# A change to a kernel

A Trainium2 kernel in raw Bass. Each change is traced through the code before it is run; then its result is given, and at the end why.

## The inputs

From the reference program:

~~~python
D_MODEL = 1024
BATCH = 1
SEQ = 512
DEPTH = 1
DEC_BATCH = 8
DEC_SEQ = 4
PAST_LEN = 4096
PAGE_SIZE = 128
N_META = 16
EPS = 1e-6
GDN_HEADS = 8
GDN_DK = 64
GDN_DV = 64
CONV_W = 4
GDN_CHUNK = 64
MLA_HEADS = 8
MLA_D_NOPE = 64
MLA_D_ROPE = 32
MLA_D_V = 64
Q_LORA = 384
KV_LORA = 256
ROPE_THETA = 10000.0
Q_BLOCK = 128
D_FF = 4 * D_MODEL
GDN_QK_W = GDN_HEADS * GDN_DK
GDN_V_W = GDN_HEADS * GDN_DV
CONV_CH = 2 * GDN_QK_W + GDN_V_W
MLA_V_W = MLA_HEADS * MLA_D_V
MIX_WIDTH = GDN_V_W + MLA_V_W
IN_SIZES = (CONV_CH, GDN_V_W, GDN_HEADS, GDN_HEADS, Q_LORA, KV_LORA, MLA_D_ROPE)
IN_COLS = CONV_CH + GDN_V_W + 2 * GDN_HEADS + Q_LORA + KV_LORA + MLA_D_ROPE
MLA_SCALE = (MLA_D_NOPE + MLA_D_ROPE) ** -0.5
kernel_name = 'hymba_gdn_mla_step'
_drawn_inputs = setup_inputs
def setup_inputs(seed: int = 0) -> dict:
    key = jax.random.key(seed)
    ks = jax.random.split(key, 24)
    f32 = jnp.float32
    n_pages = PAST_LEN // PAGE_SIZE
    n_used = DEC_BATCH * n_pages
    n_pool = (5 * n_used) // 4
    def nrm(k, shape, scale):
        return jax.random.normal(k, shape, f32) * scale
    def gain(k, shape):
        return 1.0 + 0.1 * jax.random.normal(k, shape, f32)
    page_table = jax.random.permutation(ks[6], n_pool)[:n_used].reshape(DEC_BATCH, n_pages).astype(jnp.int32)
    dt = jnp.exp(jax.random.uniform(ks[10], (DEPTH, GDN_HEADS), f32, math.log(1e-3), math.log(1e-1)))
    dt_bias = dt + jnp.log(-jnp.expm1(-dt))
    a_log = jnp.log(jax.random.uniform(ks[9], (DEPTH, GDN_HEADS), f32, 1.0, 16.0))
    return {
        'x_prompt': nrm(ks[0], (BATCH, SEQ, D_MODEL), 1.0),
        'x_sample': nrm(ks[1], (DEC_BATCH, DEC_SEQ, D_MODEL), 1.0),
        'cache_latent': nrm(ks[2], (DEPTH, n_pool, PAGE_SIZE, KV_LORA), 1.0),
        'cache_krope': nrm(ks[3], (DEPTH, n_pool, PAGE_SIZE, MLA_D_ROPE), 1.0),
        'state_conv': nrm(ks[4], (DEPTH, DEC_BATCH, CONV_W - 1, CONV_CH), 1.0),
        'state_ssm': nrm(ks[5], (DEPTH, DEC_BATCH, GDN_HEADS, GDN_DK, GDN_DV), GDN_DK ** -0.5),
        'page_table': page_table,
        'meta_tokens': nrm(ks[7], (N_META, D_MODEL), 1.0),
        'norm_mix_g': gain(ks[8], (DEPTH, D_MODEL)),
        'w_in': nrm(ks[11], (DEPTH, D_MODEL, IN_COLS), D_MODEL ** -0.5),
        'conv_w': nrm(ks[12], (DEPTH, CONV_W, CONV_CH), CONV_W ** -0.5),
        'a_log': a_log,
        'dt_bias': dt_bias,
        'gdn_norm_g': gain(ks[13], (DEPTH, GDN_DV)),
        'q_norm_g': gain(ks[14], (DEPTH, Q_LORA)),
        'w_q_b': nrm(ks[15], (DEPTH, Q_LORA, MLA_HEADS, MLA_D_NOPE + MLA_D_ROPE), Q_LORA ** -0.5),
        'kv_norm_g': gain(ks[16], (DEPTH, KV_LORA)),
        'w_kv_b': nrm(ks[17], (DEPTH, KV_LORA, MLA_HEADS, MLA_D_NOPE + MLA_D_V), KV_LORA ** -0.5),
        'w_out': nrm(ks[18], (DEPTH, MIX_WIDTH, D_MODEL), MIX_WIDTH ** -0.5),
        'norm_mlp_g': gain(ks[19], (DEPTH, D_MODEL)),
        'w_up': nrm(ks[20], (DEPTH, D_MODEL, D_FF), D_MODEL ** -0.5),
        'w_down': nrm(ks[21], (DEPTH, D_FF, D_MODEL), D_FF ** -0.5),
        'final_norm_g': gain(ks[22], (D_MODEL,)),
    }
def setup_inputs(seed=0):
    import zlib
    import numpy as np
    out = dict(_drawn_inputs(seed))
    spreads = {}
    factors = {'cache_latent': 3.067, 'cache_krope': 5.683, 'q_norm_g': 5.974}
    for name, (base, spread) in spreads.items():
        noise = np.random.default_rng([zlib.crc32(name.encode()), seed]).standard_normal(out[name].shape)
        drawn = base * np.exp(spread * noise) if base else spread * noise
        out[name] = jnp.asarray(drawn.astype(out[name].dtype))
    for name, factor in factors.items():
        out[name] = (out[name] * factor).astype(out[name].dtype)
    return out
~~~

## The kernel

This version passes the check below. Parts that the changes do not touch are left out, as marked.

~~~python
from contextlib import ExitStack
import numpy as np
import concourse.bass as bass
from concourse import mybir
F32 = mybir.dt.float32
F32R = mybir.dt.float32r
I32 = mybir.dt.int32
ALU = mybir.AluOpType
ACT = mybir.ActivationFunctionType
AX_ = mybir.AxisListType.X
P = 128
DM = 1024
DT = DM // P
NP = 528
BS, TS = 8, 4
NS = BS * TS
T = NP + NS
META = 16
SEQ = 512
HALVES = [(0, 288), (288, 272)]
H = 8
DK = 64
CH = 16
NU = T // CH
NUP = NP // CH
PAIRS = H // 2
EPS = 1e-6
DN, DR = 64, 32
KV = 256
# ... lines 30 to 34 left out
WC = 256
# ... lines 36 to 38 left out
def shape_constants():
# ... lines 40 to 52 left out
    c["m_lower"] = same & (j[None, None] < t[:, None, None])
# ... lines 54 to 57 left out
    c["bmask"] = t[:, None] // TS == np.arange(4)[None]
    c["causal"] = np.where(row[None] <= row[:, None], 0.0, NEG)
    b4, tt = row // 32, row % TS
    kb, kt = np.arange(NS) // TS, np.arange(NS) % TS
    c["newmask"] = np.stack([np.where((kb[None] == g * 4 + b4[:, None]) & (kt[None] <= tt[:, None]), 0.0, NEG)
                             for g in range(2)], 1)
    pos = np.concatenate([np.arange(NP), np.tile(PAGE * NPAGE + np.arange(TS), BS)]).astype(np.float32)
    inv = (np.float32(10000.0) ** (-np.arange(DR // 2, dtype=np.float32) / np.float32(DR // 2))).astype(np.float32)
    ang = (pos[None] * inv[:, None]).astype(np.float32).astype(np.float64)
    cos, sin = np.cos(ang), np.sin(ang)
    c["rope"] = np.concatenate([cos, cos, -sin, sin] * 2, 0)
# ... lines 69 to 75 left out
    reset[0:NP:CH] = 0
    reset[NP::TS] = 0
# ... lines 78 to 81 left out
    at, where = 0, {}
# ... lines 83 to 88 left out
VEC = {}
for _name, _n in (("g_mlp", 8), ("g_q", 3), ("g_kv", 2), ("conv_w", 48), ("g_gdn", 1),
                  ("a_log", 1), ("dt_bias", 1)):
    VEC[_name] = (sum(n for _, n in VEC.values()), _n)
NVEC = sum(n for _, n in VEC.values())
def build(nc, big_at, row_at, a):
# ... lines 95 to 99 left out
    DVE_STEP = steps_in_order("norms_inverted a_abs gates beta_negated rl_diff decay_diff or_sum or_normed "
                              "ql_copied q_padded q_split")
    limit = nc.sbuf_usable_end
    def put(name, shape, dt, at):
        size = int(np.prod(shape[1:])) * 4
        assert at + size <= limit, (name, at + size, limit)
        return nc.alloc_sbuf_tensor_at(name, shape, dt, offset=at), at + (size + 31 & ~31)
    at = nc.sbuf_base + 31 & ~31
    nbig = sum(n for _, n in big_at.values())
    nrow = sum(n for _, n in row_at.values())
    HT, at = put("HT", [P, DT, T], F32, at)
    x_at = at
    XH, at = put("XH", [P, DT, T], F32R, at)
    XL, at = put("XL", [P, DT, T], F32R, at)
# ... lines 114 to 118 left out
    WH, WL = [None, None], [None, None]
    WH[0], at = put("WH0", [P, DT, WC], F32R, at)
# ... lines 121 to 126 stand in the diff
    TMP, at = put("TMP", [P, 2, T], F32, at)
    RSTD, at = put("RSTD", [P, T], F32, at)
    EPST, at = put("EPST", [P, 1], F32, at)
# ... lines 130 to 132 left out
    MIXT, _ = put("MIXT", [P, DT, T], F32, r0)
    XS = [put(f"XS{i}", [P, DM], F32, r0 + i * DM * 4)[0] for i in range(2)]
    GM, at = put("GM", [P, DM], F32, r0 + 2 * DM * 4)
    XR, _ = put("XR", [P, 2, 5], F32, at)
    VBD, r2 = put("VBD", [P, PAIRS, NU, 2, CH], F32, r1)
    XN, _ = put("XN", [P, 5, DM], F32, r2)
    ZG, r3 = put("ZG", [P, PAIRS, T], F32, r2)
    LATT, at = put("LATT", [P, 2, T], F32, r3)
    KROPE, at = put("KROPE", [P, T], F32, at)
    spec_at = at
    SPEC, at = put("SPEC", [P, T], F32, at)
    CQ, at = put("CQ", [P, 3, T], F32, at)
    TAIL, r4 = put("TAIL", [P, 12, 48], F32, at)
    XP, CV = [None, None], [None, None]
    XPW = 3 + NP + BS * 7
# ... lines 148 to 151 left out
    CSN, at = put("CSN", [BS * 3, 12 * P], F32, at)
    CST3, conv_end = put("CST3", [P, 12, BS * 3], F32, at)
    CONVO, _ = put("CONVO", [48, 12 * P], F32, raw_at)
    LNAT, _ = put("LNAT", [P, 5, KV + DR], F32, raw_at + DT * WC * 4)
    at = r4
    AX, ATX, P1, TI, KDX, VB = [], [], [], [], [], []
    for i in range(2):
        for name, held, shape in (("AX", AX, [P, 2, P]), ("ATX", ATX, [P, P]), ("P1_", P1, [P, P]),
                                  ("TI", TI, [P, P]), ("KDX", KDX, [P, P]), ("VB", VB, [P, DK])):
            t, at = put(f"{name}{i}", shape, F32, at)
            held.append(t)
    AB2, at = put("AB2", [P, 2, P], F32, at)
    AB4, at = put("AB4", [P, 2, P], F32, at)
    B8, at = put("B8", [P, P], F32, at)
    P2, at = put("P2", [P, P], F32, at)
    P4, at = put("P4", [P, P], F32, at)
    YB, at = put("YB", [P, DK], F32, at)
    VNX, at = put("VNX", [P, PAIRS, DK], F32, at)
    VNC, at = put("VNC", [P, DK], F32, at)
    OS, at = put("OS", [P, DK], F32, at)
    SD, at = put("SD", [P, PAIRS, DK], F32, at)
    ST, at = put("ST", [P, PAIRS, DK], F32, at)
    gdn_end = at
    ROWS, at = put("ROWS", [H, nrow], F32, r4)
    SCR, at = put("SCR", [H, T], F32, at)
# ... lines 177 to 182 stand in the diff
    KBD, _ = put("KBD", [P, PAIRS, NU, 2, CH], F32, x_at)
    QBD, _ = put("QBD", [P, PAIRS, NU, 2, CH], F32, x_at + DT * T * 4)
    GW, _ = put("GW", [P, 2, NU, CH], F32, tmp_at)
    SS, at = put("SS", [P, PAIRS, BS, DK], F32, w_at)
    OR, at = put("OR", [P, NU + 1, DK], F32, at)
    W1, at = put("W1", [P, 4, DK], F32, at)
# ... lines 189 to 200 stand in the diff
    assert at <= r2
    PT[0], at = put("PT0", [P, 5, P], F32, r2)
    PT[1], at = put("PT1", [P, 5, P], F32, at)
    SMX, at = put("SMX", [P, 3, 4], F32, at)
    KRN4, at = put("KRN4", [P, NS], F32, at)
    CNEW, at = put("CNEW", [NS, KV], F32, at)
    OLT, at = put("OLT", [P, 2, 2, P], F32, at)
    assert at <= r3
    WQ, at = put("WQ", [P, 3, H, P], F32, raw_at)
    WKB, at = put("WKB", [P, 2, H * DN], F32, at)
    assert at <= w_at
    KRN, PE_, PTE = [], [], []
    at = r4
    for i in range(2):
        for name, held, shape in (("KRN", KRN, [P, 4, 4, DR]), ("PE", PE_, [P, 512]), ("PTE", PTE, [P, 4, P])):
            t, at = put(f"{name}{i}", shape, F32, at)
            held.append(t)
    ACC, at = put("ACC", [P, 2, KV], F32, at)
    SME, at = put("SME", [P, 2, 4], F32, at)
# ... lines 220 to 225 stand in the diff
    CN = [put(f"CN{i}", [P, 4, 4, KV + DR], F32, cn_at)[0] for i, cn_at in enumerate((w_at, x_at + 4 * 4 * (KV + DR) * 4, r1))]
    QH, at = put("QH", [P, 2, 9, P], F32R, x_at)
    QLO, at = put("QLO", [P, 2, 9, P], F32R, at)
    at = w_at + 4 * 4 * (KV + DR) * 4
    WKBT, _ = put("WKBT", [DN, H, KV], F32, at)
    CTH, CTL = [], []
    for i in range(4):
        if i == 3:
            assert at <= w_at + 4 * DT * WC * 4
            at = raw_at + 2048
        t, at = put(f"CTH{i}", [P, 512], F32R, at)
        CTH.append(t)
        t, at = put(f"CTL{i}", [P, 512], F32R, at)
        CTL.append(t)
    assert at <= raw_at + DT * WC * 4
    CT_BANKS = (0, 1, 2, 7)
    NH, at = put("NH", [P, DT, T], F32R, r1)
    NL, at = put("NL", [P, DT, T], F32R, at)
# ... lines 244 to 247 left out
    YO, _ = put("YO", [P, 5, DM], F32, r1)
    GF, at = put("GF", [P, DM], F32, r0)
# ... lines 250 to 256 stand in the diff
        made = {}
        def sem(name):
            if name not in made:
                made[name] = ctx.enter_context(nc.semaphore(name))
            return made[name]
        def ps(name, shape, dt=F32):
            return ctx.enter_context(nc.psum_tensor(name, shape, dt))
        PS = ps("PS", [P, 8, 512])
        def cst(name):
            o, n = big_at[name]
            return CST[:, o:o + n]
        def vecs(name, k=0, rows=P):
            o, _ = VEC[name]
            return VECS[0:rows, o + k:o + k + 1]
        class Chain:
            def __init__(self, eng, name):
                self.eng, self.sem, self.n = eng, sem(name), 0
            def __call__(self, ins):
                self.n += 1
                ins.then_inc(self.sem, 1)
# ... lines 277 to 280 left out
        def load_pages(eng, kind, i0, slot, b, signal):
            _, pages = nc.values_load_multi_w_load_instructions(
# ... lines 283 to 288 left out
        ident, ones = cst("ident"), cst("ones")
        headmask = cst("headmask")
        block = ctx.enter_context(nc.Block())
        @block.sync
        def _(sp):
# ... lines 294 to 319 left out
            for i in range(5):
                n = min(P, NP - P * i)
                store(a["lat_p"][P * i:P * i + n, :], LNAT[0:n, i, 0:KV])
                store(a["kr_p"][P * i:P * i + n, :], LNAT[0:n, i, KV:KV + DR])
            store(a["lat_s"], LNAT[16:48, 4, 0:KV])
            store(a["kr_s"], LNAT[16:48, 4, KV:KV + DR])
# ... lines 326 to 330 left out
            sp.dma_start(WQ[:, :, :, :], a["wq"]).then_inc(sem("wq_in"), 16)
# ... lines 332 to 374 left out
        def _(pe):
# ... lines 376 to 409 left out
            def spread_norm(i):
                pe.wait_ge(sem("rows_in"), 16)
                pe.wait_ge(sem("dve_step"), DVE_STEP["norms_inverted"])
# ... lines 413 to 418 left out
            def gates_to_columns():
                pe.wait_ge(sem("rows_in"), 16)
                pe.wait_ge(sem("dve_step"), DVE_STEP["gates"])
# ... lines 422 to 489 left out
            for i, (src, banks) in enumerate(((BROW[:, 1, :], (2, 3)), (SCR[:, :], (4, 5)))):
                if i == 0:
                    pe.wait_ge(sem("p_copied"), 22)
                else:
                    pe.wait_ge(sem("qk_normed"), 8)
                    pe.wait_ge(sem("dve_step"), DVE_STEP["beta_negated"])
                for (c, n), b in zip(HALVES, banks):
# ... lines 497 to 510 left out
            for i in range(5):
# ... lines 512 to 516 left out
                pe.transpose(PS[0:n, 4 + i % 2, KV:KV + DR], KROPE[0:DR, P * i:P * i + n],
                             ident[0:DR, 0:DR]).then_inc(sem("lat_t"), 1)
# ... lines 519 to 552 left out
            def kv(u):
                if u >= 1:
                    pe.wait_ge(sem("kv_copied"), u)
                for p in range(PAIRS):
                    rows = slice(32 * p, 32 * p + 32)
                    pe.matmul(PS[rows, 3, 0:P], KBD[:, p, u, :, :], ident, start=True, stop=True)
# ... lines 559 to 564 stand in the diff
                last.then_inc(sem("ks_mm"), 1)
                if u >= 1:
                    pe.wait_ge(sem("or_done"), u)
                for p in range(PAIRS):
                    last = pe.matmul(PS[32 * p:32 * p + 32, 7, 0:width], QBD[:, p, u, :, :], state(p), start=True,
                                     stop=True)
                last.then_inc(sem("qs_mm"), 1)
# ... lines 572 to 578 stand in the diff
                pe.wait_ge(sem("atx_done"), u + 1)
                pe.matmul(PS[:, 7, 256:256 + DK], ATX[u % 2][:, :], VNC[:, :], start=True, stop=True)\
                  .then_inc(sem("a_mm"), 1)
            pe.wait_ge(sem("compact"), 3)
            pe.wait_ge(sem("lat_rows"), 5)
# ... lines 584 to 589 stand in the diff
                    pe.wait_ge(sem("qbd_done"), PAIRS)
# ... lines 591 to 601 stand in the diff
                s4(u + 1)
            pe.wait_ge(sem("ss_in"), 16)
            for g in range(2):
# ... lines 605 to 609 left out
                c1(u, lambda p: SS[:, p, 4 * g:4 * g + 4, :], 4 * DK)
# ... lines 611 to 625 left out
            def gdn_transposes(banks):
                for b in banks:
                    for q in range(4 * b, min(4 * b + 4, 18)):
# ... lines 629 to 659 stand in the diff
                last.then_inc(sem("pe_step"), 1)
            def new_scores(g):
                if g == 0:
                    pe.wait_ge(sem("dve_step"), DVE_STEP["q_padded"])
# ... lines 664 to 667 left out
                for u in range(8):
                    pe.matmul(PS[:, 7, 0:NS], QF[:, g, u, :], LATT[:, u % 2, NP:T], start=(u == 0), stop=False)
                pe.matmul(PS[:, 7, 0:NS], QRF[:, g, :], KRN4[:, :], start=False, stop=True).then_inc(sem("new_sc"), 1)
# ... lines 671 to 673 left out
            def new_values(g):
                pe.wait_ge(sem("new_ptc"), g + 1)
                if g:
                    pe.wait_ge(sem("new_acc"), 1)
# ... lines 678 to 683 stand in the diff
                for (c, n), b in zip(HALVES, (4 + 2 * (h % 2), 5 + 2 * (h % 2))):
                    for k in range(2):
                        last = pe.matmul(PS[0:DN, b, 0:n], WKB[:, k, DN * h:DN * h + DN], LATT[:, k, c:c + n],
# ... lines 687 to 689 left out
            pe.wait_ge(sem("gdn_out"), 5)
            pe.wait_ge(sem("dve_step"), DVE_STEP["ql_copied"])
# ... lines 692 to 704 left out
            def scores(n):
                h, i = STEPS[n]
                q0, nq = QTILES[i]
# ... lines 708 to 714 stand in the diff
                last.then_inc(sem("sc_done"), 1)
            def transposes(n):
                h, i = STEPS[n]
                nq = QTILES[i][1]
# ... lines 719 to 722 left out
                for k in range(i):
                    pe.transpose(PS[:, 6, P * k:P * k + nq], p[0:nq, META + P * k:META + P * k + P],
                                 ident[0:nq, 0:nq])
                pe.transpose(PS[0:META, 7, 0:nq], p[0:nq, 0:META], ident[0:nq, 0:nq]).then_inc(sem("pt_mm"), 1)
            def prompt_values(n):
                h, i = STEPS[n]
                nq = QTILES[i][1]
# ... lines 730 to 732 left out
                for k in list(range(i)) + [4]:
                    kn = KBLOCKS[k][1]
                    last = pe.matmul(PS[64:128, 7, 0:nq], VN[0:kn, k, 64 * h:64 * h + 64], PT[n % 2][0:kn, k, 0:nq],
# ... lines 736 to 751 left out
            pe.wait_ge(sem("dve_step"), DVE_STEP["q_split"])
# ... lines 753 to 862 left out
        def _(act):
# ... lines 864 to 935 left out
            def gates_log():
                act.wait_ge(sem("dve_step"), DVE_STEP["a_abs"])
# ... lines 938 to 940 left out
            for m in range(22):
# ... lines 942 to 982 left out
                if m == 14:
                    head_roots()
                    act.wait_ge(sem("p_copied"), 15)
                    squares("cq", lambda d: CQ[:, d, :], 3)
# ... lines 987 to 1000 left out
            act.wait_ge(sem("dve_step"), DVE_STEP["rl_diff"])
# ... lines 1002 to 1008 left out
            for p in range(PAIRS):
                act.wait_ge(sem("qk_normed"), p + 1)
                for par in range(2):
                    last = act.activation(KBD[:, p, :, par, :], KQT[:, PAIRS + p, :].rearrange("p (u t) -> p u t", t=CH),
                                          ACT.Copy, scale=cst("hind")[:, par:par + 1])
                last.then_inc(sem("bd_done"), 1)
            act.wait_ge(sem("dve_step"), DVE_STEP["decay_diff"])
            act.activation(GW[:, :, :, :], GW[:, :, :, :], ACT.Exp, scale=-1.0).then_inc(sem("act_step"), 1)
            for i in range(5):
                n = min(P, T - P * i)
                act.wait_ge(sem("lat_t"), i + 1)
                act.activation(LNAT[0:n, i, :], PS[0:n, 4 + i % 2, 0:KV + DR], ACT.Copy).then_inc(sem("lat_rows"), 1)
# ... lines 1021 to 1040 left out
            def copy_kv(u):
# ... lines 1042 to 1045 left out
                act.activation(VB[u % 2][:, :], PS[:, 3, P:P + DK], ACT.Copy,
                               scale=RL[:, 0, u:u + 1]).then_inc(sem("kv_copied"), 1)
            def scale_qs(u):
                act.wait_ge(sem("qs_mm"), u + 1)
                act.activation(OS[:, :], PS[:, 7, 0:DK], ACT.Copy, scale=RL[:, 3, u:u + 1]).then_inc(sem("os_done"), 1)
# ... lines 1051 to 1060 stand in the diff
                step(NU - 1)
            act.wait_ge(sem("or_done"), NU)
# ... lines 1063 to 1073 stand in the diff
                    act.wait_ge(sem("pe_step"), PE_STEP["cnew_t"])
                    act.activation(CNEW[:, :], PS[0:NS, 2, 0:KV], ACT.Copy).then_inc(sem("act_step"), 1)
                    for b in range(4):
                        last = act.activation(KRN4[32 * b:32 * b + 32, :], KROPE[0:DR, NP:T], ACT.Copy)
                    last.then_inc(sem("act_step"), 1)
                act.wait_ge(sem("k_mm"), h + 1)
                for (c, n), b in zip(HALVES, (4 + 2 * (h % 2), 5 + 2 * (h % 2))):
                    act.activation(KT[0:DN, h, c:c + n], PS[0:DN, b, 0:n], ACT.Copy)
                act.activation(KT[DN:DN + DR, h, :], KROPE[0:DR, :], ACT.Copy).then_inc(sem("k_copied"), 1)
# ... lines 1083 to 1098 left out
            def exps(n):
                h, i = STEPS[n]
                nq = QTILES[i][1]
# ... lines 1102 to 1104 left out
                sx = SMX[0:nq, n % 3, :]
                src = PS[:, 2 * (n % 3):2 * (n % 3) + 2, :].rearrange("p b n -> p (b n)")
                act.activation(PR[n % 2][0:nq, 0:META + P * i], src[0:nq, 512 - META:512 + P * i], ACT.Exp,
                               bias=sx[:, 1:2], scale=SCALE, accum_out=sx[:, 2:3]).then_inc(sem("exp_done"), 1)
            def copy_pt(n):
                h, i = STEPS[n]
                nq = QTILES[i][1]
# ... lines 1112 to 1114 left out
                if i:
                    act.activation(PT[n % 2][:, 0:i, 0:nq],
                                   PS[:, 6, 0:P * i].rearrange("p (k q) -> p k q", q=P)[:, :, 0:nq], ACT.Copy)
                act.activation(PT[n % 2][0:META, 4, 0:nq], PS[0:META, 7, 0:nq], ACT.Copy).then_inc(sem("pt_copied"), 1)
# ... lines 1119 to 1124 left out
            act.wait_ge(sem("dve_step"), DVE_STEP["q_padded"])
            act.activation(QH[:, :, 0:8, :], QF[:, :, :, :], ACT.Copy)
            act.activation(QH[:, :, 8, :], QRF[:, :, :], ACT.Copy).then_inc(sem("act_step"), 1)
# ... lines 1128 to 1202 left out
        def _(dve):
# ... lines 1204 to 1216 left out
            def invert_norms():
                dve.wait_ge(sem("act_step"), ACT_STEP["rn_root"])
                link(dve.reciprocal(RNR[:, :, :], RNR[:, :, :]))
                dve.tensor_scalar(RNR[:, 0, :], RNR[:, 0, :], DK ** -0.5, None, ALU.mult).then_inc(sem("dve_step"), 1)
# ... lines 1221 to 1237 left out
            def rotary_key():
                rope = cst("rope")
# ... lines 1240 to 1244 left out
            def gates_abs():
                dve.wait_ge(sem("act_step"), ACT_STEP["a_biased"])
                link(dve.tensor_scalar(BROW[:, 2, :], SCR[:, :], -1.0, None, ALU.mult))
                dve.tensor_tensor(BROW[:, 2, :], BROW[:, 2, :], SCR[:, :], ALU.max).then_inc(sem("dve_step"), 1)
            def gates_sums():
# ... lines 1250 to 1261 left out
                last.then_inc(sem("dve_step"), 1)
                dve.tensor_scalar(SCR[:, :], BROW[:, 0, :], -1.0, None, ALU.mult).then_inc(sem("dve_step"), 1)
# ... lines 1264 to 1322 left out
            dve.tensor_tensor(RL[:, 5, :], RL[:, 2, :], RL[:, 1, :], ALU.subtract).then_inc(sem("dve_step"), 1)
# ... lines 1324 to 1327 left out
            def halves(banks):
                for (c, n), b in zip(HALVES, banks):
                    us = slice(c // CH, (c + n) // CH)
                    yield us, PS[:, b, 0:n].rearrange("p (u t) -> p u t", t=CH)
            def by_row(k, us):
                return RL[:, k, us].unsqueeze(2).broadcast_to([P, us.stop - us.start, CH])
# ... lines 1334 to 1339 left out
            dve.tensor_scalar(GW[:, 0, :, :], GW[:, 0, :, :], 0.0, None, ALU.max).then_inc(sem("dve_step"), 1)
            dve.wait_ge(sem("act_step"), ACT_STEP["decay"])
            dve.wait_ge(sem("tile_done"), 22)
            for k, w, mask in ((1, 0, "m_lower"), (0, 1, "m_upper"), (2, 1, "m_updiag")):
                last = dve.tensor_tensor(AB1C[:, k, :, :], GW[:, w, :, :], cst(mask).rearrange("p (u t) -> p u t", t=CH),
# ... lines 1345 to 1350 left out
            link(dve.tensor_tensor(AB1C[:, 1, :, :], AB1C[:, 1, :, :], by_row(6, slice(0, NU)), ALU.mult))
            for b in range(3):
                us = slice(16 * b, min(16 * b + 16, NU))
                products = PS[:, (6, 7, 0)[b], 0:2 * CH * (us.stop - us.start)].rearrange("p (u i t) -> p i u t", i=2, t=CH)
                dve.wait_ge(sem("kk_done"), b + 1)
                for i, k in ((1, 0), (1, 1), (0, 2)):
                    last = dve.tensor_tensor(AB1C[:, k, us, :], AB1C[:, k, us, :], products[:, i], ALU.mult)
# ... lines 1358 to 1360 left out
            def expand(u):
# ... lines 1362 to 1364 left out
                for x in range(2):
                    last = dve.tensor_tensor(AX[u % 2][:, x, :].rearrange("p (h t) -> p h t", h=H),
                                             AB1C[:, x, u, :].unsqueeze(1).broadcast_to([P, H, CH]), heads, ALU.mult)
                last.then_inc(sem("ax_done"), 1)
            def add_p2(u):
                dve.wait_ge(sem("p2_mm"), u + 1)
                dve.tensor_tensor(P2[:, :], PS[:, 1, 0:P], P1[u % 2][:, :], ALU.add).then_inc(sem("p2_done"), 1)
            def add_p4(u):
                dve.wait_ge(sem("p4_mm"), u + 1)
                dve.wait_ge(sem("p2_done"), u + 1)
                dve.tensor_tensor(P4[:, :], PS[:, 1, 0:P], P2[:, :], ALU.add).then_inc(sem("p4_done"), 1)
            def add_ti(u):
                dve.wait_ge(sem("p8_mm"), u + 1)
                if u >= 2:
                    dve.wait_ge(sem("v_mm"), u - 1)
                dve.wait_ge(sem("p4_done"), u + 1)
                dve.tensor_tensor(TI[u % 2][:, :], PS[:, 1, 0:P], P4[:, :], ALU.add).then_inc(sem("ti_done"), 1)
            def rhs(u, ks):
                dve.wait_ge(sem("kv_copied"), u + 1)
                if u >= 1:
                    dve.wait_ge(sem("v_mm"), u)
                dve.scalar_tensor_tensor(YB[:, :], ks, RL[:, 4, u:u + 1], VB[u % 2][:, :], ALU.mult,
                                         ALU.add).then_inc(sem("y_done"), 1)
            pairs = cst("pairmask").unsqueeze(2).broadcast_to([P, PAIRS, DK])
            def new_values(u):
# ... lines 1390 to 1405 stand in the diff
            add_p4(0)
            add_ti(0)
            for u in range(NUP):
                dve.wait_ge(sem("ks_mm"), u + 1)
                rhs(u, PS[:, 4, 0:DK])
# ... lines 1411 to 1413 left out
                dve.wait_ge(sem("sd_done"), u + 1)
                dve.tensor_tensor(ST[:, :, :], PS[:, 6, 0:PAIRS * DK].rearrange("p (x d) -> p x d", x=PAIRS),
# ... lines 1416 to 1421 stand in the diff
            dve.wait_ge(sem("ss_in"), 16)
            bmask = cst("bmask").unsqueeze(2).broadcast_to([P, 4, DK])
            for g in range(2):
                u = NUP + g
                def own_batch(bank):
                    link(dve.tensor_tensor(W1[:, :, :], PS[:, bank, 0:256].rearrange("p (b d) -> p b d", b=4), bmask,
                                           ALU.mult))
                    return dve.tensor_reduce(RED[:, :], W1[:, :, :].rearrange("p b d -> p d b"), AX_, ALU.add)
# ... lines 1430 to 1438 left out
                dve.wait_ge(sem("vnc_done"), u + 1)
                if g == 1:
                    dve.wait_ge(sem("ssample_mm"), 2)
                for b in range(4):
                    last = dve.tensor_scalar(W2[:, b, :, :], VNX[:, :, :], cst("bmask")[:, b:b + 1], None, ALU.mult)
# ... lines 1444 to 1448 left out
                link(dve.tensor_tensor(dst, dst, EGLS[:, :, 4 * g:4 * g + 4].unsqueeze(3).broadcast_to(
                    [P, PAIRS, 4, DK]), ALU.mult))
                for i, bank in enumerate((6, 4)):
                    dve.wait_ge(sem("ssample_mm"), 2 * g + i + 1)
                    half = dst[:, :, 2 * i:2 * i + 2, :]
                    ins = dve.tensor_tensor(half, half, PS[:, bank, :].rearrange("p (b x d) -> p x b d", b=2, x=PAIRS),
                                            ALU.add)
                    if i == 1:
                        ins.then_inc(sem("ss_done"), 1)
                    else:
                        link(ins)
# ... lines 1460 to 1464 left out
            dve.tensor_reduce(RL[:, 0, :], ORQ[:, :, :], AX_, ALU.add).then_inc(sem("dve_step"), 1)
            dve.wait_ge(sem("act_step"), ACT_STEP["or_root"])
            link(dve.reciprocal(RL[:, 0, :], RL[:, 0, :]))
# ... lines 1468 to 1474 stand in the diff
                dve.wait_ge(sem("o_t"), b + 1)
                for u2 in range(2):
                    nq = 4 if b < 4 else 2 - u2
                    for par in range(2):
                        src, dst = slice(64 * u2, 64 * u2 + 64), slice(64 * par, 64 * par + 64)
                        o = PS[src, O_BANKS[b], :].rearrange("p (q x y t) -> p x q y t", q=4, x=PAIRS,
                                                             y=2)[:, :, 0:nq, par, :]
                        cols = [t[dst, 0:PAIRS, P * b:].rearrange("p x (u t) -> p x u t", t=CH)
# ... lines 1483 to 1500 stand in the diff
                src = PS[:, 1, 256 * c:256 * c + 256].rearrange("p (h g b t) -> p g b h t", h=H, g=2, b=4)
                for g in range(2):
                    for b in range(4):
                        last = dve.tensor_copy(QF[:, g, 2 * b + c, 32 * b:32 * b + 32].rearrange("p (h t) -> p h t", h=H),
                                               src[:, g, b])
            last.then_inc(sem("dve_step"), 1)
# ... lines 1507 to 1514 stand in the diff
                o, _ = big_at["newmask"]
                link(dve.tensor_tensor(PS[:, 7, 0:NS], PS[:, 7, 0:NS], CST[:, o + NS * g:o + NS * g + NS], ALU.add))
# ... lines 1517 to 1520 left out
            causal = cst("causal")
            def maxima(n):
                h, i = STEPS[n]
                nq = QTILES[i][1]
# ... lines 1525 to 1529 left out
                diagonal = src[0:nq, c:c + nq]
                link(dve.tensor_tensor(diagonal, diagonal, causal[0:nq, 0:nq], ALU.add))
                sx = SMX[0:nq, n % 3, :]
                link(dve.tensor_reduce(sx[:, 0:1], src[0:nq, 512 - META:512 + P * i], AX_, ALU.max))
                dve.tensor_scalar(sx[:, 1:2], sx[:, 0:1], -SCALE, None, ALU.mult).then_inc(sem("pmax_done"), 1)
            def scale_p(n):
                h, i = STEPS[n]
                nq = QTILES[i][1]
                dve.wait_ge(sem("exp_done"), n + 1)
                sx = SMX[0:nq, n % 3, :]
                link(dve.reciprocal(sx[:, 3:4], sx[:, 2:3]))
                p = PR[n % 2][0:nq, 0:META + P * i]
                dve.tensor_scalar(p, p, sx[:, 3:4], None, ALU.mult).then_inc(sem("pr_scaled"), 1)
            def prompt_out(n):
                h, i = STEPS[n]
                q0, nq = QTILES[i]
                dve.wait_ge(sem("pv_done"), n + 1)
                rows = slice(64 * (h % 2), 64 * (h % 2) + 64)
                dve.tensor_copy(MIXT[rows, PAIRS + h // 2, q0:q0 + nq], PS[64:128, 7, 0:nq]).then_inc(sem("po_copied"), 1)
# ... lines 1549 to 1561 left out
            low(QLO[:, :, 8, :], QRF[:, :, :], QH[:, :, 8, :]).then_inc(sem("dve_step"), 1)
# ... lines 1563 to 1574 left out
            def accumulate(n):
                g, s = n // 8, SME[:, n % 2, :]
                dve.wait_ge(sem("ce_pv"), n + 1)
                link(dve.scalar_tensor_tensor(ML[:, g, 1:2], ML[:, g, 1:2], s[:, 3:4], s[:, 2:3], ALU.mult, ALU.add))
                dve.scalar_tensor_tensor(ACC[:, g, :], ACC[:, g, :], s[:, 3:4], PS[:, 6, 0:KV], ALU.mult,
                                         ALU.add).then_inc(sem("acc_done"), 1)
# ... lines 1581 to 1619 left out
            def relu(g, j):
# ... lines 1621 to 1624 left out
                for (c, n), b in zip(HALVES, (2 * (j % 4), 2 * (j % 4) + 1)):
# ... lines 1626 to 1643 left out
            for i, (_, n) in enumerate(YTILES):
# ... lines 1645 to 1650 left out
        def _(pool):
            pool.memset(VBD[:, :, :, :, :], 0.0).then_inc(sem("vbd_zero"), 1)
            pool.wait_ge(sem("tile_done"), 22)
            for p in range(PAIRS):
                pool.wait_ge(sem("qk_normed"), PAIRS + p + 1)
                for par in range(2):
                    last = pool.tensor_scalar(QBD[:, p, :, par, :], KQT[:, p, :].rearrange("p (u t) -> p u t", t=CH),
                                              cst("hind")[:, par:par + 1], None, ALU.mult)
# ... lines 1659 to 1662 left out
            def own_parts(u):
# ... lines 1664 to 1666 left out
                pool.tensor_tensor(ATX[u % 2][:, :].rearrange("p (h t) -> p h t", h=H),
                                   AB1C[:, 2, u, :].unsqueeze(1).broadcast_to([P, H, CH]),
                                   headmask.rearrange("p (h t) -> p h t", h=H), ALU.mult).then_inc(sem("atx_done"), 1)
                pool.wait_ge(sem("ax_done"), u + 1)
                pool.tensor_tensor(P1[u % 2][:, :], AX[u % 2][:, 0, :], ident, ALU.add).then_inc(sem("p1_done"), 1)
            own_parts(0)
            own_parts(1)
            for u in range(NU):
                if u < NUP:
                    pool.wait_ge(sem("st_done"), u + 1)
                    if u >= 1:
                        pool.wait_ge(sem("sd_done"), u)
                    pool.tensor_tensor(SD[:, :, :], ST[:, :, :], EGL[:, :, u:u + 1].broadcast_to([P, PAIRS, DK]),
# ... lines 1680 to 1686 stand in the diff
                pool.wait_ge(sem(f"cn_in{n % 3}"), 256 + 192 * (n // 3))
                if n >= 3:
# ... lines 1689 to 1691 left out
                pool.tensor_copy(KRN[n % 2][:, :, :, :], CN[n % 3][:, :, :, KV:KV + DR].rearrange("p b j d -> p j b d"))                    .then_inc(sem("kr_packed"), 1)
# ... lines 1693 to 1696 left out
def laid_out(x_prompt, x_sample, cache_latent, cache_krope, state_conv, state_ssm, page_table, meta_tokens,
# ... lines 1698 to 1707 left out
    special = [w[:, r_at:r_at + DR], w[:, r_at + 16:r_at + DR], w[:, r_at:r_at + 16], w[:, 2048:2056], zero,
# ... lines 1709 to 1714 left out
    wq = np.concatenate([wq, wq[..., DN + 16:], wq[..., DN:DN + 16]], -1)
# ... lines 1716 to 1721 left out
    return {
# ... lines 1723 to 1725 left out
        "sstate": state_ssm[0].reshape(BS, PAIRS, P, DK).transpose(2, 1, 0, 3),
# ... lines 1727 to 1730 left out
        "wkb": wkv[..., 0:DN].reshape(2, P, H * DN).transpose(1, 0, 2),
        "wkbt": wkv[..., 0:DN].transpose(2, 1, 0),
        "wvb": wkv[..., DN:].reshape(2, P, H * 64).transpose(1, 0, 2),
    }
OUTS = [("y_p", (SEQ, DM)), ("y_s", (NS, DM)), ("lat_p", (NP, KV)), ("kr_p", (NP, DR)), ("conv_p", (3, 12 * P)),
        ("ssm_p", (PAIRS, 2, DK, DK)), ("lat_s", (NS, KV)), ("kr_s", (NS, DR)), ("conv_s", (BS, 3, 12 * P)),
        ("ssm_s", (BS, PAIRS, 2, DK, DK))]
SHAPES = [(1, SEQ, DM), (BS, TS, DM), (1, 1, NP, KV), (1, 1, NP, DR), (1, 1, 3, 12 * P), (1, 1, H, DK, DK),
          (1, BS, TS, KV), (1, BS, TS, DR), (1, BS, 3, 12 * P), (1, BS, H, DK, DK)]
def kernel(**inputs):
# ... lines 1741 to 1744 left out
    arrays["big"], big_at = blob(big)
# ... lines 1746 to 1751 left out
    build(nc, big_at, row_at, aps)
    r = run_bass_kernel_spmd(nc, [{"in_" + k: v for k, v in arrays.items()}], core_ids=[0])
    return tuple(r.results[0]["out_" + k].reshape(s) for (k, _), s in zip(OUTS, SHAPES))
~~~

## The check

Each version is built for the chip and then run in the instruction-level simulator with its race detector on. The run must end, and the outputs must be finite and agree with the reference within bounds. A version can fail by a data race, a semaphore race, a deadlock, NaN or inf, wrong values, a read of memory that it has not written, or a refusal by the build. The simulator fills memory that was never written with NaN and refuses most reads of bytes that still belong to an earlier tile. The race detector takes semaphore waits and drains, with what follows from them, as order. Queue order serves between TensorE's matmuls and transposes, except in the row-tile case below; on another engine it does not order a compute instruction's write after an earlier compute instruction's read, whatever the distance. It also counts as data races, when nothing orders them, two engines on one PSUM bank and 32-partition quadrant, reads included; two matmuls from different row tiles of one tiling mode into one bank and quadrant; and two Pool instructions in which different Q7 cores both read or both write the same 16 partitions, the cores being counted from each operand's start partition. A wait on an engine's compute instruction covers its earlier compute instructions. Most reads of SBUF or PSUM bytes last written under another tensor's name are refused, padding included.

## Change 1, to the kernel above

~~~diff
--- before.py
+++ after.py
@@ -121,6 +121,7 @@
     WH[1], at = put("WH1", [P, DT, WC], F32R, at)
     WL[0], at = put("WL0", [P, DT, WC], F32R, at)
     WL[1], at = put("WL1", [P, DT, WC], F32R, at)
+    cst_at = at
     CST, at = put("CST", [P, nbig], F32, at)
     VECS, at = put("VECS", [P, NVEC], F32, at)
     tmp_at = at
@@ -177,6 +178,7 @@
     BROW, at = put("BROW", [H, 3, T], F32, at)
     assert at >= conv_end
     RNR, at = put("RNR", [H, 2, T], F32, at)
+    rl_at = at
     RL, at = put("RL", [P, 7, NU], F32, at)
     EGL, at = put("EGL", [P, PAIRS, NU], F32, at)
     EGLS, at = put("EGLS", [P, PAIRS, BS], F32, at)
@@ -189,12 +191,11 @@
     W2, at = put("W2", [P, 4, PAIRS, DK], F32, at)
     RED, at = put("RED", [P, DK], F32, at)
     AB1C, at = put("AB1C", [P, 3, NU, CH], F32, at)
+    ab1c_end = at
     assert at <= w_at + 4 * DT * WC * 4
     ORQ, _ = put("ORQ", [P, NU, DK], F32, x_at + DT * T * 4)
-    QT, _ = put("QT", [96, H, T], F32, x_at)
     KT, _ = put("KT", [96, H, T], F32, x_at + DT * T * 4)
     VN, at = put("VN", [P, 5, H * 64], F32, r1)
-    QRT, at = put("QRT", [P, T], F32, at)
     PR, PT = [None, None], [None, None]
     PR[0], at = put("PR0", [P, NP], F32, at)
     PR[1], at = put("PR1", [P, NP], F32, at)
@@ -220,6 +221,11 @@
     ML, at = put("ML", [P, 2, 4], F32, at)
     WVB, at = put("WVB", [P, 2, H * 64], F32, max(at, gdn_end))
     PG, at = put("PG", [1, BS * NPAGE], I32, at)
+    mask_at = cst_at + 4 * big_at["m_lower"][0]
+    places = [at + 4 * T * i for i in range(3)] + [tmp_at + 4 * T * i for i in range(3)] + [ab1c_end, mask_at]
+    assert places[2] + 4 * T <= rl_at and ab1c_end + 4 * T <= cst_at and mask_at % 32 == 0
+    QRT, _ = put("QRT", [P, HALVES[0][1]], F32, mask_at + 4 * T)
+    QT = [put(f"QT{h}", [96, T], F32, places[h])[0] for h in range(H)]
     QF, at = put("QF", [P, 2, 8, P], F32, spec_at)
     QRF, at = put("QRF", [P, 2, P], F32, at)
     assert at <= r4
@@ -250,7 +256,7 @@
     YR, at = put("YR", [P, 2, 5], F32, at)
     YTILES = [(META + P * i, P) for i in range(4)] + [(NP, NS)]
     STEPS = [(h, i) for h in range(H) for i in (4, 0, 3, 1, 2)]
-    O_BANKS = (4, 5, 6, 7, 0)
+    O_BANKS = (0, 1, 2, 3, 0)
     QTILES = [(0, META)] + [(META + P * i, P) for i in range(4)]
     KBLOCKS = [(META + P * i, P) for i in range(4)] + [(0, META)]
     with ctx:
@@ -559,6 +565,8 @@
                     last = pe.matmul(PS[rows, 3, P:P + DK], VBD[:, p, u, :, :], cst("ident2"), start=True, stop=True)
                 last.then_inc(sem("kv_mm"), 1)
             def c1(u, state, width):
+                if u >= 1:
+                    pe.wait_ge(sem("vnc_done"), u)
                 for p in range(PAIRS):
                     last = pe.matmul(PS[32 * p:32 * p + 32, 4, 0:width], KBD[:, p, u, :, :], state(p), start=True,
                                      stop=True)
@@ -572,7 +580,7 @@
             def c2(u):
                 pe.wait_ge(sem("ti_done"), u + 1)
                 pe.wait_ge(sem("y_done"), u + 1)
-                pe.matmul(PS[:, 5, 0:DK], TI[u % 2][:, :], YB[:, :], start=True, stop=True).then_inc(sem("v_mm"), 1)
+                pe.matmul(PS[:, 4, 256:256 + DK], TI[u % 2][:, :], YB[:, :], start=True, stop=True).then_inc(sem("v_mm"), 1)
             def c4(u):
                 pe.wait_ge(sem("vnc_done"), u + 1)
                 pe.wait_ge(sem("os_done"), u + 1)
@@ -584,6 +592,18 @@
             pe.wait_ge(sem("conv_rows"), 3)
             for step in (s1, s2, s3, kv, s4):
                 step(0)
+            products = [(x, k) for x in range(2 * H) for k in range(3)]
+            def query_product():
+                if products:
+                    x, k = products.pop(0)
+                    h, (c, n) = x // 2, HALVES[x % 2]
+                    if k == 0 and x:
+                        pe.wait_ge(sem("q_copied"), x)
+                        pe.wait_ge(sem("q_rotated"), x)
+                    ins = pe.matmul(PS[:, 5, 0:n], WQ[:, k, h, :], CQ[:, k, c:c + n], start=(k == 0), stop=(k == 2))
+                    if k == 2:
+                        ins.then_inc(sem("q_mm"), 1)
+            pe.wait_ge(sem("wq_in"), 16)
             for u in range(NUP):
                 pe.wait_ge(sem("st_done"), u + 1)
                 if u == 0:
@@ -591,11 +611,14 @@
                 c1(u, lambda p: ST[:, p, :], DK)
                 s1(u + 1)
                 c2(u)
+                query_product()
                 s2(u + 1)
                 pe.wait_ge(sem("vnx_done"), u + 1)
                 pe.wait_ge(sem("kv_copied"), u + 1)
                 pe.matmul(PS[:, 6, 0:PAIRS * DK], KDX[u % 2][:, :], VNX[:, :, :], start=True, stop=True)\
                   .then_inc(sem("s_mm"), 1)
+                if u % 2:
+                    query_product()
                 c4(u)
                 s3(u + 1)
                 kv(u + 1)
@@ -629,31 +652,18 @@
                         last = pe.transpose(PS[:, O_BANKS[b], P * (q % 4):P * (q % 4) + P], OR[:, 2 * q:2 * q + 2, :],
                                             ident)
                     last.then_inc(sem("o_t"), 1)
-            pe.wait_ge(sem("wq_in"), 16)
-            for h in range(H):
-                if h == 3:
-                    pe.wait_ge(sem("dve_step"), DVE_STEP["or_normed"])
-                    gdn_transposes(range(4))
-                if h >= 2:
-                    pe.wait_ge(sem("q_copied"), h - 1)
-                    pe.wait_ge(sem("q_rotated"), h - 1)
-                for (c, n), b in zip(HALVES, (2 * (h % 2), 2 * (h % 2) + 1)):
-                    for k in range(3):
-                        last = pe.matmul(PS[:, b, 0:n], WQ[:, k, h, :], CQ[:, k, c:c + n], start=(k == 0), stop=(k == 2))
-                last.then_inc(sem("q_mm"), 1)
-            pe.wait_ge(sem("q_copied"), H - 1)
-            pe.wait_ge(sem("q_rotated"), H - 1)
-            gdn_transposes([4])
+            pe.wait_ge(sem("dve_step"), DVE_STEP["or_normed"])
+            gdn_transposes(range(4))
             pe.wait_ge(sem("wkb_in"), 16)
-            pe.wait_ge(sem("gdn_out"), 4)
             def absorb_queries():
                 pe.wait_ge(sem("wkbt_in"), 16)
-                pe.wait_ge(sem("q_copied"), H)
-                pe.wait_ge(sem("q_rotated"), H)
+                pe.wait_ge(sem("q_copied"), 2 * H)
+                pe.wait_ge(sem("q_rotated"), 2 * H)
+                pe.wait_ge(sem("gdn_out"), 3)
                 for h in range(H):
                     for c in range(2):
                         last = pe.matmul(PS[:, 1, 256 * c + NS * h:256 * c + NS * h + NS], WKBT[:, h, P * c:P * c + P],
-                                         QT[0:DN, h, NP:T], start=True, stop=True)
+                                         QT[h][0:DN, NP:T], start=True, stop=True)
                 last.then_inc(sem("pe_step"), 1)
                 for c in range(2):
                     last = pe.transpose(PS[0:NS, 2, P * c:P * c + P], LATT[:, c, NP:T], ident)
@@ -678,6 +688,8 @@
                 pe.matmul(PS[:, 6, 0:KV], PTE[0][0:NS, 0, :], CNEW[:, :], start=True, stop=True)                  .then_inc(sem("new_pv"), 1)
             for h in range(H):
                 if h == 4:
+                    pe.wait_ge(sem("gdn_out"), 1)
+                    gdn_transposes([4])
                     absorb_queries()
                 if h >= 2:
                     pe.wait_ge(sem("k_copied"), h - 1)
@@ -708,7 +720,7 @@
                 if n >= 3:
                     pe.wait_ge(sem("exp_done"), n - 2)
                 b = 2 * (n % 3)
-                q = QT[:, h, q0:q0 + nq]
+                q = QT[h][:, q0:q0 + nq]
                 last = pe.matmul(PS[0:nq, b, 512 - META:512], q, KT[:, h, 0:META], start=True, stop=True)
                 if i:
                     last = pe.matmul(PS[0:nq, b + 1, 0:P * i], q, KT[:, h, META:META + P * i], start=True, stop=True)
@@ -1051,10 +1063,16 @@
             act.wait_ge(sem("act_step"), ACT_STEP["rl_exp"])
             for step in (copy_ab2, copy_ab4, copy_b8, copy_kv):
                 step(0)
+            def copy_query(x):
+                act.wait_ge(sem("q_mm"), x + 1)
+                c, n = HALVES[x % 2]
+                act.activation(QT[x // 2][0:DN, c:c + n], PS[0:DN, 5, 0:n], ACT.Copy).then_inc(sem("q_copied"), 1)
             for u in range(NUP):
                 copy_ab2(u + 1)
                 scale_qs(u)
                 copy_ab4(u + 1)
+                if u % 2 and u < 4 * H:
+                    copy_query(u // 2)
                 copy_b8(u + 1)
                 copy_kv(u + 1)
             for step in (copy_ab2, copy_ab4, copy_b8, copy_kv):
@@ -1063,11 +1081,6 @@
             act.activation(ORQ[:, :, :], OR[:, 0:NU, :], ACT.Square).then_inc(sem("act_step"), 1)
             act.wait_ge(sem("dve_step"), DVE_STEP["or_sum"])
             act.activation(RL[:, 0, :], RL[:, 0, :], ACT.Sqrt, scale=1.0 / DK, bias=EPSC).then_inc(sem("act_step"), 1)
-            for h in range(H):
-                act.wait_ge(sem("q_mm"), h + 1)
-                for (c, n), b in zip(HALVES, (2 * (h % 2), 2 * (h % 2) + 1)):
-                    last = act.activation(QT[0:DN, h, c:c + n], PS[0:DN, b, 0:n], ACT.Copy)
-                last.then_inc(sem("q_copied"), 1)
             for h in range(H):
                 if h == 4:
                     act.wait_ge(sem("gdn_out"), 5)
@@ -1390,16 +1403,27 @@
                 dve.wait_ge(sem("v_mm"), u + 1)
                 if u >= 1:
                     dve.wait_ge(sem("a_mm"), u)
-                ins = dve.tensor_tensor(VNX[:, :, :], PS[:, 5, 0:DK].unsqueeze(1).broadcast_to([P, PAIRS, DK]), pairs,
+                ins = dve.tensor_tensor(VNX[:, :, :], PS[:, 4, 256:256 + DK].unsqueeze(1).broadcast_to([P, PAIRS, DK]), pairs,
                                         ALU.mult)
                 if u < NUP:
                     ins.then_inc(sem("vnx_done"), 1)
-                dve.tensor_copy(VNC[:, :], PS[:, 5, 0:DK]).then_inc(sem("vnc_done"), 1)
+                dve.tensor_copy(VNC[:, :], PS[:, 4, 256:256 + DK]).then_inc(sem("vnc_done"), 1)
             def output(u):
                 dve.wait_ge(sem("a_mm"), u + 1)
                 dve.wait_ge(sem("os_done"), u + 1)
                 dve.tensor_tensor(OR[:, u, :], PS[:, 7, 256:256 + DK], OS[:, :], ALU.add).then_inc(sem("or_done"), 1)
             dve.memset(ST[:, :, :], 0.0).then_inc(sem("st_done"), 1)
+            rope = cst("rope")
+            def rotate_query(x):
+                h, (c, n) = x // 2, HALVES[x % 2]
+                q = QT[h][DN:DN + DR, c:c + n]
+                dve.wait_ge(sem("q_mm"), x + 1)
+                dve.wait_ge(sem("q_copied"), x + 1)
+                if x:
+                    dve.wait_ge(sem("q_rotated"), x)
+                dve.tensor_tensor(q, PS[64:96, 5, 0:n], rope[64:96, c:c + n], ALU.mult)
+                link(dve.tensor_tensor(QRT[64:96, 0:n], PS[96:128, 5, 0:n], rope[96:128, c:c + n], ALU.mult))
+                dve.tensor_tensor(q, q, QRT[64:96, 0:n], ALU.add).then_inc(sem("q_rotated"), 1)
             expand(0)
             add_p2(0)
             expand(1)
@@ -1416,6 +1440,8 @@
                                   SD[:, :, :], ALU.add).then_inc(sem("st_done"), 1)
                 output(u)
                 add_p4(u + 1)
+                if u % 2 and u < 4 * H:
+                    rotate_query(u // 2)
                 if u + 2 < NU:
                     expand(u + 2)
                 add_ti(u + 1)
@@ -1468,7 +1494,6 @@
             dve.memset(OR[:, NU, :], 0.0)
             dve.tensor_tensor(OR[:, 0:NU, :], OR[:, 0:NU, :], RL[:, 0, :].unsqueeze(2).broadcast_to([P, NU, DK]),
                               ALU.mult).then_inc(sem("dve_step"), 1)
-            rope = cst("rope")
             def gate_outputs(b):
                 if b == 0:
                     dve.wait_ge(sem("gain_in"), 1)
@@ -1483,18 +1508,8 @@
                                 [:, :, u2:u2 + 2 * nq - 1:2, :] for t in (MIXT, ZG)]
                         last = dve.tensor_tensor(cols[0], o, cols[1], ALU.mult)
                 last.then_inc(sem("gdn_out"), 1)
-            for h in range(H):
-                if h >= 4:
-                    gate_outputs(h - 4)
-                dve.wait_ge(sem("q_mm"), h + 1)
-                for (c, n), b in zip(HALVES, (2 * (h % 2), 2 * (h % 2) + 1)):
-                    dve.tensor_tensor(QT[DN:DN + DR, h, c:c + n], PS[64:96, b, 0:n], rope[64:96, c:c + n], ALU.mult)
-                    last = dve.tensor_tensor(QRT[64:96, c:c + n], PS[96:128, b, 0:n], rope[96:128, c:c + n], ALU.mult)
-                link(last)
-                dve.tensor_tensor(QT[DN:DN + DR, h, :], QT[DN:DN + DR, h, :], QRT[64:96, :],
-                                  ALU.add).then_inc(sem("q_rotated"), 1)
-                dve.wait_ge(sem("q_rotated"), h + 1)
-            gate_outputs(4)
+            for b in range(5):
+                gate_outputs(b)
             dve.wait_ge(sem("q_zeroed"), 1)
             dve.wait_ge(sem("pe_step"), PE_STEP["ql_mm"])
             for c in range(2):
@@ -1507,8 +1522,9 @@
             for g in range(2):
                 for b in range(4):
                     c0 = NP + 16 * g + 4 * b
-                    last = dve.tensor_copy(QRF[32 * b:32 * b + 32, g, 32 * b:32 * b + 32].rearrange(
-                        "p (h t) -> p h t", h=H), QT[DN:DN + DR, :, c0:c0 + TS])
+                    for h in range(H):
+                        q = slice(32 * b + TS * h, 32 * b + TS * h + TS)
+                        last = dve.tensor_copy(QRF[32 * b:32 * b + 32, g, q], QT[h][DN:DN + DR, c0:c0 + TS])
             last.then_inc(sem("dve_step"), 1)
             for g in range(2):
                 dve.wait_ge(sem("new_sc"), g + 1)
@@ -1680,7 +1696,7 @@
                                        ALU.mult).then_inc(sem("sd_done"), 1)
                 if u + 2 < NU:
                     own_parts(u + 2)
-            pool.wait_ge(sem("q_mm"), H)
+            pool.wait_ge(sem("q_mm"), 2 * H)
             pool.memset(QF[:, :, :, :], 0.0)
             pool.memset(QRF[:, :, :], 0.0).then_inc(sem("q_zeroed"), 1)
             for n in range(16):
~~~

### Trace

1. Hunks in order.
   - `cst_at`, `rl_at` and `ab1c_end` record addresses.
   - The single `QT` and the wide `QRT` go, so `PR0/PR1` move down.
   - Eight `QT[h]` `[96,T]` tensors and a 288-column `QRT` are placed.
   - `O_BANKS` becomes (0,1,2,3,0).
   - `c1` gains a `vnc_done` wait, and `c2` writes bank 4 columns 256:320.
   - Query products go into bank 5 inside the chunk loop.
   - The old query loop goes, and `gdn_transposes([4])` moves to `h == 4`.
   - ACT gets `copy_query`, DVE gets `rotate_query`, and the readers of `QT` are reindexed.
   - Pool waits for `q_mm` 16.

2. Product count. `products` has 16*3 = 48 entries. Even trips issue one and odd trips two, so trips 0 and 1 give x=0, k=0,1,2, and trips 30 and 31 give x=15. NUP = 33, so trip 32 finds the list empty. `q_mm` reaches 16. `copy_query(u // 2)` and `rotate_query(u // 2)` run at odd u < 32, so x = 0..15. Each count matches its waits.

3. Can the three queues lock? At u=1 PE issues k=1 and k=2 before `c4(1)`. ACT runs `scale_qs(1)` and `copy_ab4(2)` first. The latter presumably needs `s2(2)`, which PE issues before the odd product. PE `c4(1)` needs `os_done` 2, given before `copy_query(0)`. DVE reaches `rotate_query(0)` after `output(1)` and `add_p4(2)`, whose inputs PE issues without a query wait. At u=2, k=0 waits for `q_copied` 1 and `q_rotated` 1. Both come from trip 1, and `c2(2)` already needs the `ti_done` that follows the rotation. At u=30 the values are 15 and 15, from trip 29. No cycle appears.

4. Bank 5. An accumulation group stays open across other matmuls. The Trainium skill's PSUM page says a starting matmul clears bits only in its own bank and quadrants, and the printed interleaved writers use 1, 3, 4, 6 and 7. The targets of some `s1..s3` matmuls are left out. The earlier bank 5 readers printed are the latent copies, closed by `pe.wait_ge(sem("lat_rows"), 5)`. ACT reads partitions 0:64 and DVE 64:128. DVE also waits for `q_copied` x+1, and the next start waits for both, so no conflict remains there.

5. Bank 4 is now shared by `c1` and `c2`. `c1(u)` fills 0:64, DVE `rhs` reads it and increments `y_done`, and `c2` waits for that. DVE reads 256:320 twice, and `vnc_done` on the second read covers the first. `c1(u+1)` waits for `vnc_done` u+1. For samples, `c1` is 256 wide and ends at column 255. The state product writes all of bank 4 from `W2`, built after `dve.wait_ge(sem("vnc_done"), u + 1)`. The PE wait on `W2` stands in left-out lines. `c2(34)` follows `c1(34)`, which already wrote this bank before the change.

6. Rotation hazards on DVE. The first product writes `q`, the second writes `QRT`, and `link` on the second covers the first. The sum then reads both. Is `QRT` overwritten under an earlier read at the next x? `dve.wait_ge(sem("q_rotated"), x)` orders that. The SBUF inputs `q` and `QRT` both start at 64. The products take one PSUM and one SBUF input, which is legal.

7. Places `tmp_at + 2240*i`. `TMP` takes 4480 bytes and `RSTD` 2240, exactly three tensors, so `EPST` is untouched. `GW` lies there and is consumed into `AB1C` before the loop. `QT[3]` is first written at x=6, u=13, after `q_mm` 7. PE had by then waited for loop results of DVE that are later than all `GW` uses.

8. Place `ab1c_end`. From `w_at`: 8192+9216+1024+4096+256+6720 = 29504, plus 2240 = 31744, below 32768. `CN0` ends at 18432. `WKBT` is placed with `_`, so it spans 18432 to 26624 and the CT pairs start at 18432 too. `CTL2` spans 28672 to 30720 and does overlap `QT[6]`. Is it written while h=6 scores still read? Before the change, `QH` lay over all the old `QT` heads in its range, so the page stage already had to follow the scores. The CT writes stand in left-out lines and appear to belong to that stage.

9. Place `mask_at`. `QT[7]` covers 560 columns, all of `m_lower`, and `QRT` the next 288. The printed mask users are the `AB1C` products before the loop. If `m_upper` follows, 848 columns fit in 1120; the order is in left-out lines. DVE's first `QRT` write waits for `q_mm` 1, and PE had waited for `ti_done`, so the old mask reads are ordered.

10. Places 0 to 2. `at` is 14400+4096+1024 = 19520 bytes past `r4`, and the end is 26240. The assertion needs `ROWS` to have at least 12800 bytes. `nrow` is left out, so that total cannot be formed. The bytes belonged to row tensors whose reads PE finished before `q_mm` 1.

11. Removed waits. `gdn_out` 4 guarded banks 4..7; outputs now use 0..3. K products in 4..7 come after `or_normed`, which follows the last DVE and ACT reads of those banks. The fifth transpose reuses bank 0 after `gdn_out` 1, and `absorb_queries` uses banks 1 and 2 after `gdn_out` 3. ACT waits for `gdn_out` 5 at h=4, and the fifth transpose is issued at PE's h=4 before anything needing that ACT copy. `KT` over `ORQ` is covered by `or_sum`.

12. Early inputs. `wq_in` is waited for before the loop. SP issues that load after the latent stores; its exact wait is left out, and nothing printed ties it to the loop's end. `CQ` survives until Pool's `q_mm` 16 wait, before `QF` is cleared. The `QRF` copies name columns 32b+4h, as the old rearrangement did, and follow `ql_mm`, before which PE waited for `q_rotated` 16. `PR1` now ends at `r1` + 14464, below `r2` = `r1` + 17920.

13. Weighing. No fault is established. The riskiest new access is the reuse of bank 4 by `c2` beside `c1`, closed by `pe.wait_ge(sem("vnc_done"), u)`. The remaining doubt is in left-out lines: loads keyed to old query counts or to the earlier fifth transpose, and the size of `ROWS`. A pass is expected, with a data race next.

Verdict before the run: it passes the check (chance of passing: 73 in 100).

### Result

The version passed the check.

## Why change 1 passed

A near version deadlocked:

~~~text
DeadlockException: Deadlock detected!
simulate(): machine quiescent with 10 timeline(s) still parked — deadlock:
  Core 0: PE waits for DVE, DVE waits for PE.
  The program has branches, so an instruction said to be still to come may never run.
  Core 0: PE is stuck at I-3421 (Matmult, kernel.py:603): q_rotated (Sem191) is 0 and must be >= 1. DVE I-13599 (TensorTensor, kernel.py:1426) would add 1, but comes 10 instructions after I-13584, where DVE is stuck; 15 more instructions would add to it.
[cut]
~~~

From that version to this one:

~~~diff
--- before.py
+++ after.py
@@ -197,5 +197,4 @@
     KT, _ = put("KT", [96, H, T], F32, x_at + DT * T * 4)
     VN, at = put("VN", [P, 5, H * 64], F32, r1)
-    QRT, at = put("QRT", [P, T], F32, at)
     PR, PT = [None, None], [None, None]
     PR[0], at = put("PR0", [P, NP], F32, at)
@@ -226,4 +225,5 @@
     places = [at + 4 * T * i for i in range(3)] + [tmp_at + 4 * T * i for i in range(3)] + [ab1c_end, mask_at]
     assert places[2] + 4 * T <= rl_at and ab1c_end + 4 * T <= cst_at and mask_at % 32 == 0
+    QRT, _ = put("QRT", [P, HALVES[0][1]], F32, mask_at + 4 * T)
     QT = [put(f"QT{h}", [96, T], F32, places[h])[0] for h in range(H)]
     QF, at = put("QF", [P, 2, 8, P], F32, spec_at)
@@ -1069,9 +1069,9 @@
                 act.activation(QT[x // 2][0:DN, c:c + n], PS[0:DN, 5, 0:n], ACT.Copy).then_inc(sem("q_copied"), 1)
             for u in range(NUP):
-                if u % 2 == 0 and u:
-                    copy_query(u // 2 - 1)
                 copy_ab2(u + 1)
                 scale_qs(u)
                 copy_ab4(u + 1)
+                if u % 2 and u < 4 * H:
+                    copy_query(u // 2)
                 copy_b8(u + 1)
                 copy_kv(u + 1)
@@ -1441,6 +1441,6 @@
                 output(u)
                 add_p4(u + 1)
-                if u % 2 == 0 and u:
-                    rotate_query(u // 2 - 1)
+                if u % 2 and u < 4 * H:
+                    rotate_query(u // 2)
                 if u + 2 < NU:
                     expand(u + 2)
~~~

The riskiest point is the bank 5 handshake between the three queues. PE starts product x with `k == 0` at an even trip, and first waits for `q_copied` and `q_rotated` to reach x. That wait stands after `c2(u)` and ahead of `s2(u + 1)` and the `s_mm` matmul of the same trip. The release must therefore come from an earlier trip or stand ahead of any work that needs what PE issues after that wait. It does: `if u % 2 and u < 4 * H:` runs `copy_query(0)` and `rotate_query(0)` in trip 1, after PE has issued k=1 and k=2, and PE needs them in trip 2.

The near version ran `rotate_query(u // 2 - 1)` at even trips, after `output(u)` and `add_p4(u + 1)`. In trip 2 the rotation of x=0 then stood behind DVE work that needs PE's later matmuls of trip 2, while PE stood at x=1 waiting for it. The message shows this: PE is stuck at a Matmult with `q_rotated` at 0 and 1 needed, and DVE is stuck 10 instructions before the TensorTensor that would add 1. Which semaphore holds DVE is cut. The printed code closes the cycle in any case: `output(2)` waits for the `a_mm` of `c4(2)`, which PE issues only after its own wait. The same diff also moves `QRT` out of the bytes of `VBD`, which `kv` still reads in the loop; that is a separate fault, which the message does not report. The rule comes from the code and the message: queues are in order, so a release must not stand behind work that the waiter has still to issue.

On a chip. No chip run of this version is shown, and a pass in the simulator leaves that open.

The trace in hindsight. The forecast was right. Step 3 decided it, with the right trips: the releases come in trip 1, PE needs them in trip 2, and in trip 30 the values are 15 and 15 from trip 29. Recounted and correct are 48 products, 29504 and 31744 bytes, 19520 and 26240 bytes, 12800 for `ROWS`, and 14464 against 17920.

Step 8 rested on a guess about the CT writes over `QT[6]`, and its support is weak: old head 6 began 13440 bytes into the old `QT`, under `QLO`, since `QH` is only 9216 bytes. Steps 5, 9, 10 and 12 also leaned on left-out lines. The pass settles those doubts for the simulator: the `ROWS` assertion, the mask order, the `W2` wait, the load order and the CT writes.

To carry over. When work is interleaved into a loop across in-order queues, find the trip in which each wait is released, and check that the release does not stand behind work the waiting engine issues only after that wait.
